# A change to a kernel

A Trainium2 kernel in Tile. Each change is traced through the code before it is run; then its result is given, and at the end why.

## The inputs

From the reference program:

~~~python
D_MODEL = 1024
BATCH = 1
SEQ = 512
DEPTH = 1
D_MIX = D_MODEL
D_RET = D_MIX // 2
D_POOL = D_MIX - D_RET
RET_HEADS = 8
RET_HEAD_DIM = D_RET // RET_HEADS
RET_CHUNK = 128
ROPE_BASE = 10000.0
POOL_WINDOWS = (2, 4, 8, 16)
POOL_GROUPS = len(POOL_WINDOWS)
POOL_GROUP_DIM = D_POOL // POOL_GROUPS
D_IN_PROJ = 4 * D_RET + D_POOL
N_EXPERTS = 32
TOP_K = 4
D_EXPERT = D_MODEL
SWIGLU_LIMIT = 7.0
SWIGLU_ALPHA = 1.702
PLE_DIM = 256
NORM_EPS = 1e-5
GN_EPS = 1e-5
CHUNK = 64
ROPE_THETA = 10000.0
RMS_EPS = 1e-6
NEG_INF = -1e30
A_HEADS = 8
A_HEAD_DIM = 64
A_WIDTH = A_HEADS * A_HEAD_DIM
IDX_HEADS = 8
IDX_DIM = 64
IDX_ROPE_DIM = 32
TOPK_MAX = 256
SPARSE_Q_BLOCK = 32
B_HEADS = 8
B_NOPE_DIM = 64
B_ROPE_DIM = 32
B_QK_DIM = B_NOPE_DIM + B_ROPE_DIM
B_V_DIM = 64
B_WIDTH = B_HEADS * B_V_DIM
Q_LORA = 384
KV_LORA = 256
DENSE_Q_BLOCK = 128
D_MIX_2 = A_WIDTH + B_WIDTH
_drawn_inputs = setup_inputs
def setup_inputs(seed=0):
    out = dict(first_inputs(seed))
    for name, value in second_inputs(seed + 1).items():
        if name != "x":
            out[name + "_2"] = value
    return out
def setup_inputs(seed=0):
    import zlib
    import numpy as np
    out = dict(_drawn_inputs(seed))
    spreads = {}
    factors = {'expert_b_gate_up': 5.548,
     'expert_b_down': 6.203,
     'norm_ple_w': 8.0,
     'norm_gain_2': 6.672,
     'a_q_norm_2': 8.0,
     'a_k_norm_2': 8.0,
     'b_q_latent_norm_2': 8.0,
     'b_kv_latent_norm_2': 8.0,
     'b_q_norm_2': 8.0,
     'b_k_norm_2': 8.0}
    for name, (base, spread) in spreads.items():
        noise = np.random.default_rng([zlib.crc32(name.encode()), seed]).standard_normal(out[name].shape)
        drawn = base * np.exp(spread * noise) if base else spread * noise
        out[name] = __import__('jax').numpy.asarray(drawn.astype(out[name].dtype))
    for name, factor in factors.items():
        out[name] = (out[name] * factor).astype(out[name].dtype)
    return out
~~~

## The kernel

This version passes the check below. Parts that the changes do not touch are left out, as marked.

~~~python
import math
from contextlib import ExitStack
import numpy as np
import concourse.bass as bass
import concourse.tile as tile
from concourse import mybir
F32 = mybir.dt.float32
F32R = mybir.dt.float32r
BF16 = mybir.dt.bfloat16
I32 = mybir.dt.int32
U32 = mybir.dt.uint32
AF = mybir.ActivationFunctionType
ALU = mybir.AluOpType
AX = mybir.AxisListType
S = 512
D = 1024
NE = 32
TOPK = 4
CAP = 96
FEW = 64
LESS = [i >= 2 and (i % 2 == 0 or i == 31) for i in range(NE)]
NT = 4
FAR = 4096.0
# ... lines 24 to 30 stand in the diff
DENSE = 2.0
DENSE_ON = 0.7
CHOSEN = 1.5
WARM = 10
GUESS, STEP = 2667363328, 1.58454729
ORDER = ((0, 2, 4, 6, 1, 3, 5, 7), (0, 2, 1, 3, 4, 6, 5, 7), (0, 1, 2, 3, 4, 5, 6, 7))
def const_tables():
# ... lines 38 to 43 left out
    t["iota"] = np.broadcast_to(p.astype(f32), (128, 128))
# ... lines 45 to 47 left out
    t["tok"] = np.stack([t1 // 16, t1 % 16], axis=1).astype(f32)
    t["sel"] = (p[:, None] % 32 == np.arange(32)[None, :]).astype(f32)
# ... lines 50 to 54 left out
    ranks[[i for i in range(NE) if not LESS[i]] + [i for i in range(NE) if LESS[i]]] = np.arange(NE)
    t["ranks"] = np.broadcast_to(np.concatenate([ranks, ranks + NE]), (128, 2 * NE))
    t["second"] = (NE * (p[:, None] // NE)).astype(f32)
    t["caps"] = np.broadcast_to(np.where(LESS, FEW, CAP).astype(f32), (128, NE))
# ... lines 59 to 75 left out
    for k, a in t.items():
        i = 1 if k in late else 0
        a = np.asarray(a, f32).reshape(128, -1)
        parts[i].append(a)
# ... lines 80 to 96 left out
    tabs = []
    for d in (64, 32):
# ... lines 99 to 101 left out
        for f in (np.cos, np.sin):
            tabs.append(f(ang).astype(f32).reshape(NT, 128, half).transpose(1, 0, 2).reshape(128, -1))
# ... lines 104 to 107 left out
        self.part = part
    def tile(self, *a, **kw):
        return self.part
# ... lines 111 to 113 left out
    def tile(self, *a, **kw):
        self.pools.append(self.pools.pop(0))
        return self.pools[-1].tile(*a, **kw)
class Kern:
# ... lines 118 to 125 left out
    def next(self, ring):
        ring.append(ring.pop(0))
        return ring[-1]
# ... lines 129 to 135 left out
    def split(self, raw, k, n, dst=None, parts=1, after=None):
# ... lines 137 to 140 left out
        hi, lo = dst
# ... lines 142 to 148 left out
    def mm3(self, out, a, b, first, last):
        mm = self.nc.tensor.matmul
        mm(out, a[0], b[0], start=first, stop=False)
        mm(out, a[1], b[0], start=False, stop=False)
        mm(out, a[0], b[1], start=False, stop=last)
# ... lines 154 to 182 left out
        ps = (pool or self.tr).tile([128, n, m], F32, tag="tr", name="tr")
# ... lines 184 to 190 left out
    def split_in(self, ps, dst, sl, which="hl"):
        dh, dl = dst
        if "h" in which:
            self.nc.scalar.activation(dh[:, :, sl], ps, AF.Copy)
        if "l" in which:
            self.nc.vector.tensor_tensor(out=dl[:, :, sl], in0=ps, in1=dh[:, :, sl].bitcast(F32), op=ALU.subtract)
# ... lines 197 to 202 left out
    def tok(self, t):
        return slice(t * 128, t * 128 + 128)
    def wsrc(self, w, k0, nk, n0, n):
        return w[k0 * 128:(k0 + nk) * 128, n0:n0 + n].rearrange("(k p) n -> p k n", p=128)
    def linear(self, w, n0, n, acts, epilogue, kt=8, by_tile=False, raw=None, then=None):
# ... lines 208 to 215 left out
        for pair in ((0, 1), (2, 3)):
            ps = {t: self.mm.tile([128, 512], F32, tag="mm", name="mm") for t in pair}
            for c0 in range(0, kt, ck):
                if c0 not in res:
                    res[c0] = self.split(raw[c0], ck, n, parts=2) if raw else self.wchunk(self.wsrc(w, c0, ck, n0, n), ck, n)
                hi, lo = res[c0]
# ... lines 222 to 252 left out
    def by_tile(self, res, acts, sl, order=(0, 1)):
        ah, al = acts
        out = []
        for half in res:
            ps = self.mm.tile([128, 512], F32, tag="mm", name="mm")
            for c in order:
                hi, lo = half[c]
# ... lines 260 to 268 left out
    def run(self):
        tc, nc, I = self.tc, self.nc, self.I
        with ExitStack() as g:
            self.con = g.enter_context(tc.tile_pool(name="con", bufs=1))
            self.dr = g.enter_context(tc.tile_pool(name="dr", bufs=1, space=bass.MemoryType.DRAM))
            self.h = self.con.tile([128, NT, D], F32, name="h")
            self.hn_d = self.dr.tile([S, D], F32, name="hn_d")
# ... lines 276 to 279 left out
            with ExitStack() as a:
# ... lines 281 to 287 left out
                with ExitStack() as f:
                    Q = f.enter_context(tc.tile_pool(name="mq", bufs=2, reuse_waits="tile"))
# ... lines 290 to 295 left out
    def psum(self, f, name, mm, tr, **more):
        PS = bass.MemoryType.PSUM
        self.mm = f.enter_context(self.tc.tile_pool(name="mm" + name, bufs=mm, space=PS))
        self.tr = f.enter_context(self.tc.tile_pool(name="tr" + name, bufs=tr, space=PS))
# ... lines 300 to 339 left out
    def front(self, f):
        tc, nc, I = self.tc, self.nc, self.I
        self.psum(f, "f", 4, 4)
        P = f.enter_context(tc.tile_pool(name="fs", bufs=1))
        B8 = f.enter_context(tc.tile_pool(name="f8", bufs=4))
        A = f.enter_context(tc.tile_pool(name="fp", bufs=1))
        T2 = f.enter_context(tc.tile_pool(name="f2", bufs=2))
# ... lines 347 to 350 left out
        ps = self.tr.tile([128, 512], F32, tag="tr", name="tr")
# ... lines 352 to 357 left out
        first, last = slice(0, 512), slice(512, D)
# ... lines 359 to 398 left out
        def rope(dst, is_k):
            def ep(t, ps):
# ... lines 401 to 405 left out
                tp = self.transpose4(flat)
# ... lines 407 to 419 left out
        ys = []
# ... lines 421 to 423 left out
                ps = self.tr.tile([128, 4, 128], F32, tag="tr", name="tr")
# ... lines 425 to 438 left out
                pss = [self.tr.tile([128, 4, 128], F32, tag="tr", name="tr") for _ in range(2)]
# ... lines 440 to 446 left out
                yps = self.tr.tile([128, 8, 64], F32, tag="tr", name="tr")
# ... lines 448 to 474 left out
        def pool_mix():
# ... lines 476 to 479 left out
                ps = self.tr.tile([128, 4, 128], F32, tag="tr", name="tr")
# ... lines 481 to 492 left out
            for gi in range(4):
                ps = self.tr.tile([128, 512], F32, tag="tr", name="tr")
                nc.tensor.matmul(ps, wp[:, gi, :], pooled[:, gi, :], start=True, stop=True)
                yield
                nc.scalar.activation(ch[:, gi, :], ps, AF.Copy, scale=psc[:, gi:gi + 1])
                nc.vector.scalar_tensor_tensor(out=cl[:, gi, :], in0=ps, scalar=psc[:, gi:gi + 1], in1=ch[:, gi, :].bitcast(F32),
                                               op0=ALU.mult, op1=ALU.subtract)
        def silu(t, ps):
            gg = T2.tile([128, 512], F32, tag="v2", name="gg")
            nc.scalar.activation(gg, ps, AF.Silu, scale=rn[:, t:t + 1])
            nc.vector.tensor_tensor(out=ys[t], in0=ys[t], in1=gg, op=ALU.mult)
            self.split_in(self.transpose4(ys[t]), cd[1], self.tok(t))
# ... lines 505 to 507 left out
        nc.scalar.activation(T2.tile([128, 512], F32, tag="v2", name="early")[:, 0:1], ys[3][:, 0:1], AF.Silu)
# ... lines 509 to 518 left out
        s2 = [[R.tile([128, 1], F32, tag=f"rs{t}{j}", name="rs", bufs=1) for j in range(2)] for t in range(NT)]
        def turned(t, half):
            o = slice(512 * half, 512 * half + 512)
            yield
            ps = self.transpose4(self.h[:, t, :], 4 * half)
            nc.scalar.activation(hT[t][:, 4 * half:4 * half + 4, :], ps, AF.Copy)
            self.sumsq(self.h[:, t, o], s2[t][half])
            yield
            if half:
                nc.scalar.dma_start(self.y_d[self.tok(t), :], self.h[:, t, :])
                yield from self.router(t, hT[t], s2[t], hg[t], R)
        hg = {}
        def gained(t, half):
            o = slice(512 * half, 512 * half + 512)
            hg[t] = hg.get(t, []) + [T2.tile([128, 512], F32, tag="rt1", name="hg")]
            nc.gpsimd.tensor_tensor(out=hg[t][half], in0=self.h[:, t, o], in1=self.rgain[:, o], op=ALU.mult)
        for t in range(NT):
            for half in range(2):
                o = slice(512 * half, 512 * half + 512)
                xt = T2.tile([128, 512], F32, tag="v2", name="xt")
                nc.gpsimd.dma_start(xt, I["x"][0, self.tok(t), o])
                ps, = self.by_tile(res[half:half + 1], cat, self.tok(t))
                nc.vector.tensor_tensor(out=self.h[:, t, o], in0=ps, in1=xt, op=ALU.add)
                gained(t, half)
                self.fill(turned(t, half), 2.0)
        self.drain()
    def router_setup(self, T4):
        nc, I, c, C = self.nc, self.I, self.c, self.rp
        self.rgain = self.bcast_row(T4, I["norm_moe_w"], D, "g_moe", tag="t4")
# ... lines 548 to 554 left out
        for k in ("before", "ones", "iota"):
            self.bf[k] = C.tile([128, 128], BF16, name="b_" + k)
            nc.vector.tensor_copy(self.bf[k], c[k])
        self.by_e = C.tile([128, NT, 2, NE], F32, name="by_e")
        self.G, self.posm = self.by_e[:, :, 1], self.by_e[:, :, 0]
        self.tcols0 = C.tile([128, NT, 2, 5], BF16, name="tcols0")
        self.tokens(self.tcols0, 2)
        self.mask = C.tile([128, NT, NE], BF16, name="mask")
    def router(self, t, hT, s2, hg, T):
        nc, c = self.nc, self.c
        rb, rw, bf, mask, G = self.rb, self.rw, self.bf, self.mask, self.G
        ss = T.tile([128, 1], F32, tag="rss", name="rss")
# ... lines 567 to 574 stand in the diff
        yield
        lg = T.tile([128, NE], F32, tag="lg", name="lg")
        nc.vector.scalar_tensor_tensor(out=lg, in0=lp[:, 0:NE], scalar=rs, in1=rb, op0=ALU.mult, op1=ALU.add)
        tv = T.tile([128, 8], F32, tag="tv", name="tv")
        ti = T.tile([128, 8], U32, tag="ti", name="ti")
        nc.vector.max(out=tv, in_=lg)
        nc.vector.max_index(out=ti, in_max=tv, in_values=lg)
# ... lines 582 to 587 left out
        nc.scalar.activation(ge, tv[:, 0:4], AF.Exp, bias=nm, accum_out=gs)
# ... lines 589 to 591 left out
        nc.vector.tensor_tensor(out=eq, in0=c["iota"][:, 0:NE, None].to_broadcast([128, NE, 4]),
                                in1=tf[:, None, :].to_broadcast([128, NE, 4]), op=ALU.is_equal)
        mk = T.tile([128, NE], F32, tag="mk", name="mk")
        nc.vector.tensor_reduce(out=mk, in_=eq, op=ALU.add, axis=AX.X)
# ... lines 596 to 598 left out
        nc.vector.tensor_reduce(out=G[:, t, :], in_=eg, op=ALU.add, axis=AX.X)
        yield
        pp = self.tr.tile([128, 512], F32, tag="tr", name="tr")
        for a in range(t + 1):
            nc.tensor.matmul(pp[:, 0:NE], bf["before" if a == t else "ones"], mask[:, a, :], start=(a == 0), stop=(a == t))
# ... lines 604 to 606 left out
    def tokens(self, cols, n):
        tok = self.c["tok"].rearrange("p (a t) -> p a t", a=2)
        for t in range(NT):
            self.nc.gpsimd.tensor_copy(cols[:, t, :, 0:2], tok[:, :, t][:, None, :].to_broadcast([128, n, 2]))
    def gates(self, G, cols, n, T):
        nc = self.nc
        res = T.tile([128, NT, n], F32, tag=f"res{n}", name="res", bufs=1)
        nc.vector.tensor_copy(cols[:, :, :, 2], G)
        nc.vector.tensor_tensor(out=res, in0=G, in1=cols[:, :, :, 2], op=ALU.subtract)
        nc.vector.tensor_copy(cols[:, :, :, 3], res)
        nc.vector.tensor_tensor(out=res, in0=res, in1=cols[:, :, :, 3], op=ALU.subtract)
        nc.vector.tensor_copy(cols[:, :, :, 4], res)
    def slots(self, i0, n, T, late=None):
        for t3 in self.slots_by(i0, n, T, self.tr.tile([128, 512], F32, tag="tr", name="tr"), late):
            pass
        return t3
    def slots_by(self, i0, n, T, ps, late=None):
        nc, c = self.nc, self.c
        pre = "m" if late is None else "o"
        by, cols = (self.by_e, self.tcols0) if i0 == 0 and late is None else (self.by_i, self.tcols)
        for j in range(n):
            i = i0 + j
            for t in range(NT):
                at = by[:, t, 0, i:i + 1]
                oh = T.tile([128, 128], BF16, tag="oh", name="oh", bufs=10)
                if late is None:
                    k = 2 if LESS[i] else 1
                    row = self.bf["iota"][:, None, 0:128 // k].to_broadcast([128, k, 128 // k])
                    nc.vector.tensor_scalar(oh.rearrange("p (k m) -> p k m", k=k), row, at, None, op0=ALU.is_equal)
                else:
                    nc.vector.tensor_scalar(oh, c["iota"], float((FEW if LESS[i] else CAP) + CAP * late), at, op0=ALU.add, op1=ALU.is_equal)
# ... lines 638 to 643 left out
        gi = T.tile([128, n], I32, tag=pre + "gi", name="gi", bufs=5)
        gt = T.tile([128, n], F32, tag=pre + "gt", name="gt", bufs=5)
        nc.vector.scalar_tensor_tensor(out=v, in0=tb[:, :, 0], scalar=16.0, in1=tb[:, :, 1], op0=ALU.mult, op1=ALU.add)
        nc.vector.tensor_scalar(z, v, 0.0, c["far"], op0=ALU.is_equal, op1=ALU.mult)
        nc.vector.scalar_tensor_tensor(out=v, in0=v, scalar=-1.0, in1=z, op0=ALU.add, op1=ALU.add)
        nc.vector.tensor_copy(gi, v)
# ... lines 650 to 664 stand in the diff
        nc.vector.tensor_reduce(out=rank[:, 1:2], in_=own, op=ALU.add, axis=AX.X)
# ... lines 666 to 681 stand in the diff
        nc.vector.tensor_scalar(cf[:, 0:NE], cf[:, 0:NE], 0.0, None, op0=ALU.max)
# ... lines 683 to 697 stand in the diff
        self.psum(f, "m", 3, 1)
        two = [self.tr, f.enter_context(tc.tile_pool(name="trn", bufs=1, space=bass.MemoryType.PSUM))]
        self.tr = Turns(list(two))
        P = f.enter_context(tc.tile_pool(name="mp", bufs=1))
        T = f.enter_context(tc.tile_pool(name="mt", bufs=2))
        sel = P.tile([128, 2, NE], F32R, name="sel")
        nc.gpsimd.memset(sel.bitcast(F32), 0.0)
        self.by_i = P.tile([128, NT, 2, NE], F32, name="by_i")
        self.tcols = P.tile([128, NT, NE, 5], BF16, name="tcols")
        self.tokens(self.tcols, NE)
        bt = P.tile([128, D], F32R, name="bt")
        ys = P.tile([128, 2, D], F32, name="ys")
# ... lines 710 to 716 stand in the diff
        X = {}
        halves = [[self.wh[0].tile([128, 2, 1024], F32R, tag=tag, name=tag) for tag in ("wh", "wl")] for _ in range(2)]
        parts = [[a[:, i] for a in pair] for i in range(2) for pair in halves]
        parts += [[P.tile([128, 1024], F32R, name=f"w{k}{i}") for k in "hl"] for i in range(2)]
        self.at_tile, self.jobs = 0, []
        def job(gen, wait=0):
            j = [self.at_tile + wait, gen]
            self.jobs.append(j)
            return j
        def step_job(j):
            try:
                j[0] += next(j[1])
            except StopIteration:
                self.jobs.remove(j)
        def next_tile():
            self.at_tile += 1
            while due := [j for j in self.jobs if j[0] <= self.at_tile]:
                step_job(due[0])
        def finish(j):
            while any(j is k for k in self.jobs):
                step_job(j)
                if not two and (other := [k for k in self.jobs if k is not j]):
                    step_job(other[0])
        def bank():
            while not two:
                yield 1
            pool = two.pop(0)
            ps = pool.tile([128, 512], F32, tag="tr", name="tr")
            return ps, lambda: two.append(pool)
# ... lines 746 to 755 stand in the diff
                next(gen)
                yield 1
            yield LAG
            tables(e, next(gen))
            free()
        def gather(e):
            m = FEW if LESS[e] else CAP
            nc.gpsimd.indirect_dma_start(out=xgs[LESS[e]][0:m], out_offset=None, in_=self.hn_d[:, :],
                                         in_offset=bass.IndirectOffsetOnAxis(ap=tabs[e][0][0:m], axis=0),
                                         bounds_check=S - 1, oob_is_err=False)
        def pair(m, tag):
            t = T.tile([128, 8, 2 * m], F32R, tag=f"{tag}{m}", name=tag)
            return t[:, :, 0:m], t[:, :, m:2 * m], t
        def turned(x, m, p):
            for j in range(2):
                ps, free = yield from bank()
                ps = ps[:, 0:4 * m].rearrange("p (n m) -> p n m", n=4)
                for i in range(4):
                    nc.tensor.transpose(ps[:, i, :], x[0:m, (4 * j + i) * 128:(4 * j + i + 1) * 128], c["ident"][0:m, 0:m])
                yield LAG
                for which in "hl":
                    self.split_in(ps, [a[:, 4 * j:4 * j + 4] for a in p[0:2]], slice(0, m), which)
                    yield 1
                free()
        def fetch(e, wait):
            while e not in tabs:
                yield 1
            gather(e)
            yield wait
            m = FEW if LESS[e] else CAP
            X[e] = pair(m, "x")
# ... lines 787 to 802 stand in the diff
                        for part in (hi, lo):
                            for n in range(2):
                                nc.tensor.matmul(ps[:, n, :], pair[2][:, k, :], part[:, n * 512:n * 512 + 512],
                                                 start=k == 0 and part is hi, stop=k == 7 and part is lo)
# ... lines 807 to 816 stand in the diff
                for n in range(2):
                    raw = T.tile([128, 1024], F32, tag="gs", name="raw")[:, 0:512]
                    both = T.tile([128, 2, 512], F32R, tag="gs", name="both")
                    hi, lo = both[:, 0], both[:, 1]
                    nc.sync.dma_start(raw, src(k * 128, 128, n * 512, 512))
                    nc.scalar.activation(hi, raw, AF.Copy)
                    nc.vector.tensor_tensor(out=lo, in0=raw, in1=hi.bitcast(F32), op=ALU.subtract)
                    self.mm3(ps[:, n, :], (pair[0][:, k, :], pair[1][:, k, :]), (hi, lo), first and k == 0, last and k == 7)
# ... lines 825 to 831 left out
        def clamped(ps, half, p):
            gu = ps.rearrange("p a (m s) -> p (a m) s", s=2)
            gt, up = (T.tile([CAP, 512], F32, tag=tag, name=tag) for tag in ("ag", "au"))
# ... lines 835 to 840 left out
            tp, free = yield from bank()
            tp = tp[:, 0:4 * CAP].rearrange("p (n m) -> p n m", n=4)
            for i in range(4):
                nc.tensor.transpose(tp[:, i, :], up[:, i * 128:(i + 1) * 128], c["ident"][0:CAP, 0:CAP])
            yield LAG
            for which in "hl":
                self.split_in(tp, [a[:, 4 * half:4 * half + 4] for a in p[0:2]], slice(0, CAP), which)
                yield 1
            free()
        def folded(ps, half, p):
            gs = T.tile([128, 2, 512], F32, tag="gs", name="gs")
            nc.scalar.activation(gs, ps, AF.Copy)
            yield 1
            v = gs.rearrange("p a (m s) -> p (a m) s", s=2)
            tp, free = yield from bank()
            tp = tp.rearrange("p (n m) -> p n m", n=8)
            for s in range(2):
                for b in range(4):
                    nc.tensor.matmul(tp[:, 4 * s + b, :], v[:, b * 128:b * 128 + 128, s], c["fold"], start=True, stop=True)
            yield LAG
            gt, up = (T.tile([128, 4, FEW], F32, tag=tag, name=tag) for tag in ("ag", "au"))
            clamp, gelu, mul = glu(gt, up)
            clamp(tp[:, 0:4], tp[:, 4:8])
            free()
# ... lines 865 to 869 left out
            for which in "hl":
                self.split_in(up, [a[:, 4 * half:4 * half + 4] for a in p[0:2]], slice(0, FEW), which)
                yield 1
        def scatter(ps, gate, rows, n=1):
            self.n += 1
            m = ps.shape[0]
            y = ys[0:m, self.n % 2, :]
            nc.scalar.activation(y, ps.rearrange("p a n -> p (a n)"), AF.Copy, scale=gate[0:m])
# ... lines 878 to 881 left out
        at = {}
        def expert(e):
            if e < 2:
                return bass.ds(e, 1)
            if e not in at:
                at[e] = nc.values_load(self.order[0:1, e:e + 1], engines=[mybir.EngineType.SP], min_val=0, max_val=NE - 1)
            return bass.ds(at[e], 1)
        J = {}
        def gate_up(e, half):
            few = LESS[e]
            finish(J[e, "x"])
            ps = self.mm.tile([128 if few else CAP, 2, 512], F32, tag="mm", name="mm")
            def bias(n, first):
                r = FEW if few else CAP
                nc.tensor.matmul(ps[0:r, n, :], sel[:, half, e:e + 1].to_broadcast([128, r]),
                                 bt[:, n * 512:n * 512 + 512], start=first, stop=False)
            ex = expert(e)
            yield from chunks(lambda r, n: wgu[ex, r:r + n, half * 1024:half * 1024 + 1024], ps, X[e], () if few else raws, bias, few)
            if half == 0:
                A[e] = pair(FEW if few else CAP, "a")
            J[e, half] = job((folded if few else clamped)(ps, half, A[e]), LAG)
        def down(e):
            few = LESS[e]
            finish(J[e, 0])
            ps = self.mm.tile([128 if few else CAP, 2, 512], F32, tag="mm", name="mm")
            ex = expert(e)
            for k in chunks(lambda r, n: wdn[ex, r:r + n, :], ps, A[e], few=few):
                yield
                if k == 3:
                    finish(J[e, 1])
            def out():
                scatter(ps, tabs[e][1], tabs[e][0], 2 if few else 1)
                yield 0
            job(out(), LAG)
        def overflow():
            rounds = -(-(S - FEW) // CAP)
            gi_d = self.dr.tile([rounds, CAP, NE], I32, name="gi_d")
            gt_d = self.dr.tile([rounds, CAP, NE], F32, name="gt_d")
            most = nc.values_load(self.beyond[0:1, NE:NE + 1], min_val=0, max_val=S)
            with tc.If(most > 0):
                for r in range(rounds):
                    for e0 in range(0, NE, 8):
                        gi, gt = self.slots(e0, 8, Q, r)
                        for d, a in ((gi_d, gi), (gt_d, gt)):
                            nc.sync.dma_start(d[r, :, e0:e0 + 8], a[0:CAP])
                with tc.For_i(0, NE, 1) as i:
                    here = nc.values_load(self.beyond[0:1, bass.ds(i, 1)], min_val=0, max_val=S)
                    es = bass.ds(nc.values_load(self.order[0:1, bass.ds(i, 1)], min_val=0, max_val=NE - 1), 1)
                    for r in range(rounds):
                        with tc.If(here > CAP * r):
                            gi = T.tile([CAP, 1], I32, tag="rgi", name="ogi")
                            gt = T.tile([CAP, 1], F32, tag="rgt", name="ogt")
                            for d, a in ((gi_d, gi), (gt_d, gt)):
                                nc.sync.dma_start(a, d[r, :, bass.ds(i, 1)])
                            x = T.tile([128, 1024], F32, tag="gs", name="ox")[0:CAP]
                            nc.gpsimd.memset(x, 0.0)
                            nc.gpsimd.indirect_dma_start(out=x, out_offset=None, in_=self.hn_d[:, :],
                                                         in_offset=bass.IndirectOffsetOnAxis(ap=gi[:, 0:1], axis=0),
                                                         bounds_check=S - 1, oob_is_err=False)
                            xp = pair(CAP, "x")
                            now(turned(x, CAP, xp))
                            ap = pair(CAP, "a")
                            for half in range(2):
                                ps = self.mm.tile([CAP, 2, 512], F32, tag="mm", name="mm")
                                cols = slice(half * 1024, half * 1024 + 1024)
                                pieces(lambda a, n, b, m: wgu[es, a:a + n, half * 1024 + b:half * 1024 + b + m].rearrange("o a n -> (o a) n"),
                                       ps, xp, True, True)
                                b = ys[0:CAP, 0, :]
                                row = I["expert_b_gate_up"][0, es, cols]
                                nc.sync.dma_start(b, row.to_broadcast([CAP, 1024]))
                                nc.vector.tensor_tensor(out=b, in0=ps.rearrange("p a n -> p (a n)"), in1=b, op=ALU.add)
                                now(clamped(b.rearrange("p (a n) -> p a n", a=2), half, ap))
                            ps = self.mm.tile([CAP, 2, 512], F32, tag="mm", name="mm")
# ... lines 955 to 961 stand in the diff
                nc.sync.dma_start(y[r:r + NE], I["expert_b_down"][0])
            rows = P.tile([128, NT], I32, name="rows")
            for t in range(NT):
                nc.vector.tensor_scalar(rows[:, t:t + 1], c["far"], 128.0 * t - FAR - 1, None, op0=ALU.add)
            tp, free = yield from bank()
            for t in range(NT):
                g4 = T.tile([128, 4, NE], F32, tag="g4", name="g4")
                nc.vector.tensor_copy(g4, self.G[:, t, None, :].to_broadcast([128, 4, NE]))
                yield 1
                nc.tensor.transpose(tp[:, self.tok(t)], g4.rearrange("p a e -> p (a e)"), c["ident"])
            yield LAG
            nc.scalar.activation(gT, tp, AF.Copy)
            nc.scalar.activation(bs, y, AF.Copy)
            yield 1
            for r in (32, 96):
                q = slice(r, r + NE)
                nc.vector.tensor_tensor(out=gT[q], in0=tp[q], in1=gT[q].bitcast(F32), op=ALU.subtract)
            free()
            yield 1
            nc.vector.tensor_tensor(out=bs[64:128], in0=y[64:128], in1=bs[64:128].bitcast(F32), op=ALU.subtract)
            yield 1
            for t in range(NT):
                for n in range(2):
                    ps, free = yield from bank()
                    nc.tensor.matmul(ps, gT[:, self.tok(t)], bs[:, n * 512:n * 512 + 512], start=True, stop=True)
                    yield 3
                    nc.scalar.activation(y[:, n * 512:n * 512 + 512], ps, AF.Copy)
                    free()
                nc.gpsimd.indirect_dma_start(out=self.y_d[:, :], out_offset=bass.IndirectOffsetOnAxis(ap=rows[:, t:t + 1], axis=0),
# ... lines 991 to 1011 stand in the diff
                if after is not None:
# ... lines 1013 to 1031 stand in the diff
            if self.at_tile >= ALONE and next(few, 0) != 0:
                next_tile()
        for _ in few:
# ... lines 1035 to 1040 stand in the diff
        self.psum(f, "b", 3, 1)
        self.st = f.enter_context(tc.tile_pool(name="stb", bufs=3, space=PS))
        self.po = f.enter_context(tc.tile_pool(name="po", bufs=1, space=PS))
        X = f.enter_context(tc.tile_pool(name="bx", bufs=1, reuse_waits="tile"))
        pt = X.tile([128, NT, 256], F32, tag="xh0", name="pt")
        nc.sync.dma_start(pt, I["p"][0, 0].rearrange("(t p) n -> p t n", p=128))
        wp = X.tile([128, 2, 1024], F32, tag="xl0", name="wp")
        nc.sync.dma_start(wp, self.wsrc(I["ple_proj_w"][0], 0, 2, 0, 1024))
        php = X.tile([128, 2, 2, S], F32R, tag="xl1", name="php")
        wph = X.tile([128, 2, 1024], F32R, tag="xh1", name="wph")
        xd, acts = self.halves(X, "x2")
        s2 = X.tile([128, NT], F32, name="s2")
        with ExitStack() as g:
            self.embed(g, xd, acts, pt, wp, wph, php, s2)
        self.attention(f, X, acts, s2)
    def embed(self, f, xd, acts, pt, wp, wph, php, s2):
# ... lines 1057 to 1059 left out
        T2 = f.enter_context(tc.tile_pool(name="e2", bufs=2, reuse_waits="tile"))
        self.junk = B8.tile([128, D], BF16, name="junk2")
        def inverse(x, eps, tag):
            ss = T2.tile([128, 1], F32, tag=tag, name=tag)
            self.sumsq(x, ss)
            return self.rsqrt(ss, 1, T2, eps, 1.0 / D)
        def projected(pp):
            ph, pl = php[:, 0], php[:, 1]
            flat = pt.rearrange("p t n -> p (t n)")
            for j in range(2):
                ps = self.transpose4(flat, 4 * j, pool=self.st)
                for a in range(2):
                    sl = slice(256 * j, 256 * j + 256)
                    q = ps.rearrange("p (t k) m -> p k t m", k=2)[:, a]
                    o = ph[:, a, sl].rearrange("p (t m) -> p t m", t=2)
                    nc.scalar.activation(o, q, AF.Copy)
                    nc.vector.tensor_tensor(out=pl[:, a, sl].rearrange("p (t m) -> p t m", t=2), in0=q, in1=o.bitcast(F32), op=ALU.subtract)
            lo = [T2.tile([128, D], F32R, tag="xn", name="wpl") for _ in range(2)]
            nc.scalar.activation(wph, wp, AF.Copy)
            for k in range(2):
                nc.vector.tensor_tensor(out=lo[k], in0=wp[:, k, :], in1=wph[:, k, :].bitcast(F32), op=ALU.subtract)
            for t in range(NT):
                sl = self.tok(t)
                for n in range(2):
                    nn = slice(512 * n, 512 * n + 512)
                    ps = self.mm.tile([128, 512], F32, tag="mm", name="mm")
                    for k in range(2):
                        self.mm3(ps, (ph[:, k, sl], pl[:, k, sl]), (wph[:, k, nn], lo[k][:, nn]), k == 0, k == 1)
                    self.evac(pp[:, t, nn], ps)
        def routed(t):
            nc.sync.dma_start(h[:, t, :], self.y_d[self.tok(t), :])
        def gather(t):
            ht = h[:, t, :]
            y = T4.tile([128, D], F32, tag="t4", name="y")
            nc.vector.tensor_tensor(out=y, in0=ht, in1=gp, op=ALU.mult)
            self.turn_in(y, xd, t, pool=self.st)
            rs[t] = inverse(ht, 1e-5, "ss")
        def gated(t, halves=(0, 1)):
            ht = h[:, t, :]
            for half in halves:
                o = slice(512 * half, 512 * half + 512)
                ps, = self.by_tile(res[half:half + 1], acts, self.tok(t))
                sg = T2.tile([128, 512], F32, tag="sg", name="sg")
                nc.scalar.activation(sg, ps, AF.Sigmoid, scale=rs[t])
                nc.vector.tensor_tensor(out=sg, in0=sg, in1=pp[:, t, o], op=ALU.mult)
                nc.vector.tensor_tensor(out=ht[:, o], in0=ht[:, o], in1=sg, op=ALU.add)
        def normed(t):
            ht = h[:, t, :]
            xn = T2.tile([128, D], F32, tag="xn", name="xn")
# ... lines 1109 to 1115 left out
        rs = {}
# ... lines 1117 to 1137 left out
    def attention(self, f, X, acts, s2):
        tc, nc, I, c = self.tc, self.nc, self.I, self.c
        P = f.enter_context(tc.tile_pool(name="bp", bufs=1, reuse_waits="tile"))
        slots = [f.enter_context(tc.tile_pool(name=f"b8{i}", bufs=1, reuse_waits="tile")) for i in range(7)]
        T2 = f.enter_context(tc.tile_pool(name="b2", bufs=2, reuse_waits="tile"))
        def big(slot, shape, name, dt=F32):
            return slots[slot].tile(shape, dt, tag="b8", name=name)
# ... lines 1145 to 1182 left out
        def ep_qi(t, ps):
# ... lines 1184 to 1188 left out
            tp = self.transpose4(o.rearrange("p h d -> p (h d)"))
# ... lines 1190 to 1193 left out
        def latent(x, n, gain, dh, dl, t):
# ... lines 1195 to 1197 left out
            rs = self.rsqrt(ss, 1, T2, 1e-6, 1.0 / n)
            o = T2.tile([128, 512], F32, tag="v2", name="lat", bufs=3)
            nc.vector.scalar_tensor_tensor(out=o[:, 0:n], in0=x, scalar=rs, in1=gain, op0=ALU.mult, op1=ALU.mult)
            tp = self.transpose4(o, 0, n // 128)
            nc.scalar.activation(dh[:, :, self.tok(t)], tp, AF.Copy)
            nc.vector.tensor_tensor(out=dl[:, :, self.tok(t)], in0=tp, in1=dh[:, :, self.tok(t)].bitcast(F32), op=ALU.subtract)
        def ep_ki(t, ps):
# ... lines 1205 to 1210 left out
            tp = self.transpose4(o.rearrange("p a d -> p (a d)"), 0, 1)
# ... lines 1212 to 1229 left out
                    ps = self.st.tile([128, 512], F32, tag="tr", name="tr")
# ... lines 1231 to 1255 left out
        def stream(tiles):
# ... lines 1257 to 1266 left out
                    scores[g] = ps = self.st.tile([128, 512], F32, tag="tr", name="tr")
# ... lines 1268 to 1270 left out
            for g, ((i, hs, _, v, vcol, out), grp, first, last) in enumerate(groups):
# ... lines 1272 to 1286 left out
                tp = self.transpose4(e, 0, nb, pool=self.st)
# ... lines 1288 to 1310 left out
        def ep_uq(qbT):
            def ep(t, ps):
                x = held(None, ps, 384)[:, 0:384].rearrange("p (h d) -> p h d", h=4)
                rs = unit(x, 96, t)
# ... lines 1315 to 1321 left out
        def ep_ukv(kbT, vb):
            def ep(t, ps):
                x = held(None, ps, 512).rearrange("p (h d) -> p h d", h=4)
                nc.scalar.activation(vb[:, t, :].rearrange("p (h d) -> p h d", h=4), x[:, :, 64:128], AF.Copy)
                rs = unit(x[:, :, 0:64], 64, t, krs[:, t:t + 1])
# ... lines 1327 to 1337 left out
        def dense(hf, qbT, kbT):
            def score(dst, hd, i, nk):
                nc.tensor.matmul(dst, qbT[0:100, hd, self.tok(i)], kbT[0:100, hd, 0:nk], start=True, stop=True)
            lo = 512 + 256 * hf
            return stream([(i, range(4), score, vb, lambda hd: slice(256 * hf + 64 * hd, 256 * hf + 64 * hd + 64),
                            om[:, i, lo:lo + 256]) for i in range(NT)])
        def ep_a(dst, tabs):
            def ep(t, ps):
# ... lines 1346 to 1351 left out
                rs = self.rsqrt(ss, 8, T2, 1e-6, 1.0 / 64)
# ... lines 1353 to 1356 left out
                tp = self.transpose4(o.rearrange("p h d -> p (h d)"))
# ... lines 1358 to 1387 left out
        first = dense(0, qb0, kb0)
# ... lines 1389 to 1391 left out
        self.drain(first)
# ... lines 1393 to 1426 left out
        ps = self.tr.tile([128, 4, 128], F32, tag="tr", name="tr")
# ... lines 1428 to 1435 left out
def kernel(**inputs):
# ... lines 1437 to 1439 left out
    tables, cols = const_tables()
# ... lines 1441 to 1449 left out
~~~

## The check

Each version is built for the chip and then run in the instruction-level simulator with its race detector on. The run must end, and the outputs must be finite and agree with the reference within bounds. A version can fail by a data race, a semaphore race, a deadlock, NaN or inf, wrong values, a read of memory that it has not written, or a refusal by the build. The simulator fills memory that was never written with NaN and refuses most reads of bytes that still belong to an earlier tile. Tile gives a tile its slot at its first write; tiles of one tag take their slots in the order in which the code first writes them, while other ready work may be reordered; a deadlock over slots is found when the kernel is built.

## Change 1, to the kernel above

~~~diff
--- before.py
+++ after.py
@@ -24,7 +24,7 @@
 NEG = 2.0 ** 100
 SENT = 3.0e38
 BATCHES = {0: 2, 2: 2, **{i: 4 for i in range(4, NE, 4)}}
-ALONE, LAG = 24, 5
+ALONE, LAG = 32, 5
 TURN = (0, 1, 3, 2)
 CHOOSE = 1.3
 CHOOSE_ON = 1.0
@@ -567,8 +567,9 @@
         nc.vector.tensor_tensor(out=ss, in0=s2[0], in1=s2[1], op=ALU.add)
         rs = self.rsqrt(ss, 1, T, 1e-5, 1.0 / D)
         for j in range(2):
-            nc.scalar.activation(hg[j], hg[j], AF.Copy, scale=rs)
-            nc.scalar.dma_start(self.hn_d[self.tok(t), 512 * j:512 * j + 512], hg[j])
+            o = slice(512 * j, 512 * j + 512)
+            nc.scalar.activation(self.h[:, t, o], hg[j], AF.Copy, scale=rs)
+            nc.scalar.dma_start(self.hn_d[self.tok(t), o], self.h[:, t, o])
         lp = self.tr.tile([128, 512], F32, tag="tr", name="tr")
         for k in range(8):
             nc.tensor.matmul(lp[:, 0:NE], hT[:, k, :], rw[:, k, :], start=(k == 0), stop=(k == 7))
@@ -650,15 +651,16 @@
         nc.vector.tensor_tensor(out=gt, in0=tb[:, :, 2], in1=tb[:, :, 3], op=ALU.add)
         nc.vector.tensor_tensor(out=gt, in0=gt, in1=tb[:, :, 4], op=ALU.add)
         yield gi, gt
-    def arrange(self, P, T, sel):
+    def arrange(self, P, T, sel, bank):
         nc, c = self.nc, self.c
-        cp = self.tr.tile([128, 512], F32, tag="tr", name="tr")
+        cp, free = yield from bank()
         for t in range(NT):
             nc.tensor.matmul(cp[:, 0:NE], self.bf["ones"], self.mask[:, t, :], start=(t == 0), stop=(t == NT - 1))
         key = P.tile([128, NE], F32, name="key")
         own = P.tile([128, NE], F32, name="own")
         rank = P.tile([128, 3], F32, name="rank")
         nc.vector.scalar_tensor_tensor(out=key, in0=cp[:, 0:NE], scalar=float(NE), in1=c["key"], op0=ALU.mult, op1=ALU.add)
+        free()
         nc.vector.tensor_tensor(out=own, in0=key, in1=c["sel"], op=ALU.mult)
         nc.vector.tensor_reduce(out=rank[:, 0:1], in_=own, op=ALU.add, axis=AX.X)
         nc.vector.tensor_scalar(own, key, rank[:, 0:1], None, op0=ALU.is_gt)
@@ -666,16 +668,20 @@
         for half in range(2):
             q = slice(64 * half, 64 * half + 64)
             nc.vector.tensor_scalar(sel[q, half], c["ranks"][q, 0:NE], rank[q, 1:2], None, op0=ALU.is_equal)
+        yield 1
         nc.vector.tensor_tensor(out=rank[:, 2:3], in0=rank[:, 1:2], in1=c["second"], op=ALU.add)
         perm = P.tile([64, 2 * NE], F32, name="perm")
         nc.vector.tensor_scalar(perm, c["ranks"][0:64], rank[0:64, 2:3], None, op0=ALU.is_equal)
-        kp = self.tr.tile([128, 512], F32, tag="tr", name="tr")
+        kp, free = yield from bank()
         nc.tensor.matmul(kp[:, 0:NE], rank[0:NE, 0:1].to_broadcast([NE, 128]), perm[0:NE, 0:NE], start=True, stop=True)
+        yield 2
         ki = P.tile([128, NE], I32, name="ki")
         nc.vector.tensor_copy(ki, kp[:, 0:NE])
+        free()
         self.order = P.tile([128, NE], I32, name="order")
         nc.vector.tensor_scalar(self.order, ki, NE - 1, NE - 1, op0=ALU.bitwise_and, op1=ALU.bitwise_xor)
         nc.vector.tensor_scalar(ki, ki, 5, 1023, op0=ALU.logical_shift_right, op1=ALU.bitwise_and)
+        yield 1
         cf = P.tile([128, NE + 1], F32, name="cf")
         nc.vector.tensor_copy(cf[:, 0:NE], ki)
         nc.vector.tensor_tensor(out=cf[:, 0:NE], in0=cf[:, 0:NE], in1=c["caps"], op=ALU.subtract)
@@ -683,15 +689,21 @@
         nc.vector.tensor_reduce(out=cf[:, NE:NE + 1], in_=cf[:, 0:NE], op=ALU.max, axis=AX.X)
         self.beyond = P.tile([128, NE + 1], I32, name="beyond")
         nc.vector.tensor_copy(self.beyond, cf)
-        tp = self.tr.tile([128, 512], F32, tag="tr", name="tr")
+        tp, free = yield from bank()
         for t in range(NT):
             nc.tensor.transpose(tp[0:64, self.tok(t)], self.by_e[:, t].rearrange("p a e -> p (a e)"), c["ident"])
+        yield 2
         bt = T.tile([128, S], F32, tag="ag", name="by_t")[0:64]
         nc.scalar.activation(bt, tp[0:64, :], AF.Copy)
-        bp = self.tr.tile([128, NT, 2, NE], F32, tag="tr", name="tr")
+        free()
+        yield 1
+        bp, free = yield from bank()
+        bp = bp[:, 0:2 * NT * NE].rearrange("p (t a e) -> p t a e", t=NT, a=2)
         for t in range(NT):
             nc.tensor.matmul(bp[:, t].rearrange("p a e -> p (a e)"), bt[:, self.tok(t)], perm, start=True, stop=True)
+        yield 2
         nc.vector.tensor_copy(self.by_i, bp)
+        free()
         self.gates(self.by_i[:, :, 1], self.tcols, NE, T)
     def moe(self, f, Q):
         tc, nc, I, c = self.tc, self.nc, self.I, self.c
@@ -710,7 +722,7 @@
         braw = ys[:, 0, :]
         for r in range(0, 128, NE):
             nc.scalar.dma_start(braw[r:r + NE], I["expert_b_gate_up"][0][:, r // 64 * D:r // 64 * D + D])
-        xgs = [P.tile([CAP, D], F32, name=f"xg{i}") for i in range(2)]
+        xgs = [P.tile([128, D], F32, name=f"xg{i}") for i in range(2)]
         for x in xgs:
             nc.gpsimd.memset(x, 0.0)
         tabs = {}
@@ -746,10 +758,13 @@
         def now(gen):
             for _ in gen:
                 pass
+        ready = []
         def tables(e, t3):
             for j in range(BATCHES[e]):
                 tabs[e + j] = [a[:, j:j + 1] for a in t3]
         def table(e):
+            while e and not ready:
+                yield 1
             ps, free = yield from bank()
             gen = self.slots_by(e, BATCHES[e], Q, ps)
             for _ in range(BATCHES[e]):
@@ -787,16 +802,13 @@
             yield from turned(xgs[LESS[e]], m, X[e])
         A = {}
         def chunks(src, ps, pair, raw=(), bias=None, few=False):
-            if bias is not None and not few:
-                for n in range(2):
-                    bias(n, True)
             for c0 in range(0, 8, 2):
                 w = raw.pop(0) if raw else self.load(src(c0 * 128, 256).rearrange("o (k p) n -> p (o k) n", p=128), 2, 1024)
                 for kk in range(2):
                     k = c0 + kk
                     hi, lo = self.next(parts)
                     if raw:
-                        nc.vector.tensor_copy(hi[:, 0:1], tabs[0][1])
+                        nc.vector.tensor_copy(hi[:, 0:1], first[:, NT - 1, 0:1])
                     nc.scalar.activation(hi, w[:, kk], AF.Copy)
                     nc.vector.tensor_tensor(out=lo, in0=w[:, kk], in1=hi.bitcast(F32), op=ALU.subtract)
                     if few:
@@ -807,10 +819,13 @@
                                 if bias is not None and k == 0 and part is hi:
                                     bias(n, False)
                     else:
+                        if bias is not None and k == 7:
+                            for n in range(2):
+                                bias(n, False)
                         for x, part in ((pair[0], hi), (pair[1], hi), (pair[0], lo)):
                             for n in range(2):
                                 nc.tensor.matmul(ps[:, n, :], x[:, k, :], part[:, n * 512:n * 512 + 512],
-                                                 start=bias is None and k == 0 and x is pair[0] and part is hi, stop=k == 7 and part is lo)
+                                                 start=k == 0 and x is pair[0] and part is hi, stop=k == 7 and part is lo)
                     yield k
         def pieces(src, ps, pair, first, last):
             for k in range(8):
@@ -955,7 +970,7 @@
                             pieces(lambda a, n, b, m: wdn[es, a:a + n, b:b + m].rearrange("o a n -> (o a) n"), ps, ap, True, True)
                             scatter(ps, gt, gi)
         def gated_bias():
-            y = T.tile([128, 1536], F32, tag=f"a{CAP}", name="yb")[:, 0:D]
+            y = xgs[0]
             bs = T.tile([128, 1536], F32R, tag=f"x{CAP}", name="bs")
             gT, bs = bs[:, D:1536], bs[:, 0:D]
             for r in range(0, 128, NE):
@@ -991,21 +1006,36 @@
                                              in_=y, in_offset=None, bounds_check=S - 1, oob_is_err=False, compute_op=ALU.add)
                 yield 5
         ne = self.ne
-        self.gates(self.G[:, :, 0:2], self.tcols0, 2, T)
-        tables(0, self.slots(0, BATCHES[0], Q))
-        gather(0)
-        nc.vector.tensor_copy(bt[:, 0:1], tabs[0][1])
-        nc.scalar.activation(bt, braw, AF.Copy)
-        for r in (32, 96):
-            q = slice(r, r + NE)
-            nc.vector.tensor_tensor(out=bt[q], in0=braw[q], in1=bt[q].bitcast(F32), op=ALU.subtract)
-        self.arrange(P, T, sel)
+        first = P.tile([128, NT, CAP], F32, name="first")
+        for t in range(NT):
+            nc.vector.tensor_scalar(first[:, t], c["iota"][:, 0:CAP], self.by_e[:, t, 0, 0:1], None, op0=ALU.is_equal)
+        X[0] = pair(CAP, "x")
+        xp = self.mm.tile([128, 2, 512], F32, tag="mm", name="mm")
+        for t in range(NT):
+            for k in range(8):
+                nc.tensor.matmul(xp[:, k // 4, k % 4 * CAP:k % 4 * CAP + CAP], self.h[:, t, k * 128:k * 128 + 128], first[:, t],
+                                 start=t == 0 and k % 4 == 0, stop=t == NT - 1 and k % 4 == 3)
+        for j in range(2):
+            self.split_in(xp[:, j, 0:4 * CAP].rearrange("p (n m) -> p n m", n=4), [a[:, 4 * j:4 * j + 4] for a in X[0][0:2]], slice(0, CAP))
+        def startup():
+            order = self.arrange(P, T, sel, bank)
+            next(order)
+            yield 1
+            nc.scalar.activation(bt, braw, AF.Copy)
+            for r in (32, 96):
+                q = slice(r, r + NE)
+                nc.vector.tensor_tensor(out=bt[q], in0=braw[q], in1=bt[q].bitcast(F32), op=ALU.subtract)
+                yield 1
+            raws.append(early(8, ys))
+            self.gates(self.G[:, :, 0:2], self.tcols0, 2, T)
+            yield from table(0)
+            yield from order
+            ready.append(True)
+            yield from table(2)
         def early(i, dst):
             nc.sync.dma_start(dst, self.wsrc(wgu[i // 8], 2 * (i % 4), 2, 1024 * (i // 4 % 2), 1024))
             return dst
         raws = [early(i, self.next(self.wr).tile([128, 2, 1024], F32, tag="wr", name="wr")) for i in range(8)]
-        overflow()
-        raws.append(early(8, ys))
         def stream(es):
             for e, after in zip(es, es[1:] + [None]):
                 at = es.index(e)
@@ -1013,19 +1043,17 @@
                     J[after, "x"] = job(fetch(after, 16))
                 if not LESS[e] and 4 * (at // 2) + 4 in BATCHES and at % 2 == 0:
                     job(table(4 * (at // 2) + 4))
+                if not LESS[e] and after is None:
+                    job(gated_bias(), 2)
                 yield from gate_up(e, 0)
                 if at and after is not None:
                     yield from down(es[at - 1])
-                if not LESS[e] and at == len(es) - 2:
-                    job(gated_bias())
                 yield from gate_up(e, 1)
             for e in es[-2:]:
                 yield from down(e)
-        X[0] = pair(CAP, "x")
-        now(turned(xgs[0], CAP, X[0]))
         J[0, "x"] = None
-        job(table(2))
-        J[2, "x"] = job(fetch(2, 6))
+        job(startup())
+        J[2, "x"] = job(fetch(2, 8))
         many, few = (stream([i for i in range(ne) if LESS[i] == k]) for k in (False, True))
         for _ in many:
             next_tile()
@@ -1035,6 +1063,7 @@
             next_tile()
         while self.jobs:
             next_tile()
+        overflow()
     def back(self, f):
         tc, nc, I, c = self.tc, self.nc, self.I, self.c
         PS = bass.MemoryType.PSUM
~~~

### Trace

1. Hunks in order.
 - `ALONE` goes 24 to 32: tile at which the `few` stream starts.
 - `router`: the normed row lands in `self.h[:, t, o]`, and `hn_d` is stored from there.
 - `arrange` becomes a generator taking `bank`. Its PSUM tiles `cp`, `kp`, `tp`, `bp` come from `two` with `free()`.
 - `xgs` become [128, D].
 - `ready` gates `table(e)` for e > 0.
 - `chunks`: the full-size bias moves to k == 7, and the delaying copy reads `first`.
 - `gated_bias` uses `xgs[0]` as `y`.
 - Expert 0's input comes from one-hot matmuls into an "mm" tile `xp`, with no gather.
 - `startup` is a job, `gated_bias` starts with the last full expert, `overflow()` moves to the end.

2. `self.h` overwritten. Is the residual lost? `turned` issues `dma_start(self.y_d[...], self.h[:, t, :])` before `self.router`, and back reloads by `routed(t)`. Other readers of the old rows are the transposes, `sumsq` and `gained`. `router` adds `s2[0]` and `s2[1]`, so both halves' `turned` work is already issued, and both `gained` calls precede the fill. The activation then waits on these reads through tile dependencies. No loss on the printed lines.

3. `xp` shapes. The stationary operand is `self.h[:, t, k*128:+128]`, [128 tokens, 128 features]; the moving operand is `first[:, t]`, [128, 96]; the output is [128 features, 96 slots]. Both are F32. k = 0..3 use columns 0..383 of the first bank, k = 4..7 the second. No output crosses a bank.

4. Flags of `xp`. Starts fall at t=0 with k=0 and k=4 only. Would k=1 at t=0 add onto stale data? The Trainium skill's PSUM page says a starting matmul clears the written bits of the whole 2 KiB bank in the quadrants it writes, and a later one without start overwrites where the bit is clear. So k=1,2,3 overwrite at t=0 and accumulate at t=1..3. k=0 and k=1 read the same half of h and the same mask, so they become ready together and issue in code order. Columns 384..511 are never read: `split_in` takes `0:4 * CAP`.

5. Values. `first` compares iota 0..95 with `by_e[:, t, 0, 0:1]`, the comparison `slots_by` makes for expert 0. Unfilled slots become zero columns, matching the old memset rows. Tokens at position 96 or above match nothing and go to overflow, as before.

6. Bias. `sel` and `bt` must be written in the code before the k=7 matmul. Tile 1: `startup` runs `next(order)` (`two` is full, so `bank()` does not yield and the first yield comes after `sel`), then the `bt` copy and the r=32 subtraction. Tile 2: r=96. Expert 0's k=7 code runs after tile 7. The ps rows are 96, `bias` writes 0:96, it has start False after k=0 opened both banks, and stop comes later.

7. `raws`. Eight entries, one popped every two tiles. The ninth, `early(8, ys)`, is appended at tile 3 and popped at tile 16 as expert 1's first chunk, `wgu[1]` rows 0:256. `braw` is `ys[:, 0]`, and its readers were issued at tiles 1 and 2, so the DMA is ordered after them.

8. `finish(J[1, "x"])` at tile 16. If `tabs[1]` were absent with a bank free, the loop would never step another job and the build would spin. Startup: tile 3 takes a bank in `table(0)`, tiles 3 and 4 do the two experts, the lag runs from 5 to 10, and `tables(0, ...)` sets `tabs[1]` at 10. `fetch(1)` gathers there. 10 < 16, so this closes.

9. Bank starvation at tile 16. `startup` holds `bp` (kp 10 to 12, tp 13 to 15, bp 16). `clamped(0, 0)`, due from 13, may hold the other. If so, `fetch(1)` waits and `step_job(other[0])` steps the oldest job, `startup`: it copies `by_i`, frees, sets `ready`, runs `table(2)` and frees again. The fetch then gets its bank. If `clamped` holds none, the fetch takes that bank and both progress. Either way `tabs[2]` and `tabs[3]` exist by tile 25.

10. Few stream. It starts at tile 32; `finish(J[2, "x"])` needs `tabs[2]`, present by 25. `self.order` is set inside `arrange` before `ready`, hence before `expert(2)` loads it. `table(4)` spins with `yield 1` until ready, which advances its time and ends each tile's loop.

11. `gated_bias` on `xgs[0]`. Could its DMA be issued before expert 29's transposes read that tile? `fetch(29, 16)` starts one full expert earlier: 24 many tiles plus interleaved few tiles. It issues its second transposes about 23 tiles in. The job also has wait 2, and `gate_up` finishes the fetch first. Inside that finish the job could be stepped only if no bank is free and it is the oldest other job. `y[96:128]` exists because `xgs` now has 128 rows. No later full-size fetch follows. `bs` takes the x96 slot of expert 27, whose last read is in `gate_up(27, 1)`.

12. `overflow()` at the end. The jobs are drained, so `two` holds both pools and `now(turned(...))` does not spin. `by_i`, `tcols`, `order`, `beyond` and `hn_d` are still live. Accumulating scatters into `y_d` are ordered by tile dependencies. ag tag: `by_t` sits between `clamped` tiles, and its read at tile 16 releases it.

13. Space. `first` adds 4*96*4 = 1536 bytes per partition; the [128, D] change adds none. The total cannot be formed. PSUM stays at 3*2+1+1 = 8 banks.

14. Weighing. Nothing followed to a failure. The riskiest new access is the `xp` group with a single start per bank, closed by `start=t == 0 and k % 4 == 0`. Next come the finish loops, closed by `tabs[1]` at tile 10. Residual risk is SBUF space and later bank contention in `finish`. The forecast is that the version will pass.

Verdict before the run: it passes the check (chance of passing: 79 in 100).

### Result

The version passed the check. It also gave the right result on a Trainium2 chip.

## Why change 1 passed

A near version read memory that it had not written, or went out of bounds:

~~~text
RuntimeError: Attempt to read data for sbuf tensor by_i_1883 (id: 247) accessed memory that's potentially conflicting with
  - st3_750 (line 428, 
~~~

From that version to this one:

~~~diff
--- before.py
+++ after.py
@@ -759,8 +759,11 @@
             for _ in gen:
                 pass
+        ready = []
         def tables(e, t3):
             for j in range(BATCHES[e]):
                 tabs[e + j] = [a[:, j:j + 1] for a in t3]
         def table(e):
+            while e and not ready:
+                yield 1
             ps, free = yield from bank()
             gen = self.slots_by(e, BATCHES[e], Q, ps)
@@ -1028,4 +1031,5 @@
             yield from table(0)
             yield from order
+            ready.append(True)
             yield from table(2)
         def early(i, dst):
~~~

The easiest place to break is the moment when `table(4)` is traced. `stream` queues `job(table(4 * (at // 2) + 4))` at expert 0. `slots_by` uses `self.by_e` only for `i0 == 0`, so this job reads `self.by_i`. That tile is first written by `nc.vector.tensor_copy(self.by_i, bp)` near the end of `arrange`. In the job queue that copy comes at tile 18, or at tile 16 if `finish` steps startup early.

`while e and not ready: yield 1` holds the job back. `ready.append(True)` stands after `yield from order`, so the writes of `by_i` and the call of `gates` on `tcols` are traced first.

In the near version `cp` is already freed at tile 1, so `table(4)` can take a bank and trace its one-hot comparisons on `by_i` with no earlier writer. A dependency reaches back only to accesses already traced, so nothing orders that read after the later copy. The message names `by_i` and the older tile `st3` in those bytes. Expert 4's table is the likely reader, since the message does not print the instruction. The rule comes from the check's text, that most reads of bytes that still belong to an earlier tile are refused, and from the code's order.

The trace in hindsight. The forecast was right. Step 10 touched the deciding gate: it quoted the spin of `table(4)` and placed `self.order` before `ready`. It never asked who writes `by_i` before `table(4)` reads it, which is the hazard that the near run shows. Step 14 named `xp` as the riskiest access and omitted this one.

The recount agrees: `tabs[1]` at tile 10, kp 10 to 12, tp 13 to 15, bp 16, 1536 bytes, 8 PSUM banks. Step 4's "become ready together and issue in code order" rested on a guess about the scheduler. Step 9's tile 25 assumes that a bank is free. The pass settles, for this build, the doubts over SBUF space and bank contention in `finish`.

To carry over. When setup code becomes a job that yields among other jobs, list each tile it writes late, and check that every job able to read that tile is held until the write has been traced.
